# A change to a kernel

A Trainium2 kernel in Tile. Each change is traced through the code before it is run; then its result is given, and at the end why.

## The inputs

From the reference program:

~~~python
D_MODEL = 2048
BATCH = 1
SEQ = 512
DEPTH = 1
MIX_WIDTH = D_MODEL
CONV_WIDTH = MIX_WIDTH // 2
CONV_GROUP = 128
CONV_KSIZE = 3
HEAD_DIM = 128
N_HEADS = (MIX_WIDTH - CONV_WIDTH) // HEAD_DIM
N_KV = 2
GROUP_R = N_HEADS // N_KV
ATTN_WIDTH = N_HEADS * HEAD_DIM
KV_WIDTH = N_KV * HEAD_DIM
CMP_BLOCK = 32
CMP_STRIDE = 16
CMP_HIDDEN = 2 * HEAD_DIM
SEL_BLOCK = 64
SEL_TOP_N = 16
WINDOW = 512
Q_BLOCK = 128
ROPE_THETA = 10000.0
D_FF = -(-8 * D_MODEL // (3 * 256)) * 256
IN_WIDTH = 3 * CONV_WIDTH + ATTN_WIDTH + 6 * KV_WIDTH + 3 * N_HEADS
EPS = 1e-6
NEG_INF = -1e30
FORCE_BONUS = 1e4
kernel_name = 'hymba_conv_nsa_adaln_block'
_drawn_inputs = setup_inputs
def setup_inputs(seed: int = 0) -> dict:
    key = jax.random.key(seed)
    ks = jax.random.split(key, 24)
    f32 = jnp.float32
    L = DEPTH
    def nrm(k, shape, s):
        return jax.random.normal(k, shape, f32) * s
    def gain(k, shape):
        return 1.0 + 0.02 * jax.random.normal(k, shape, f32)
    return {
        'x': nrm(ks[0], (BATCH, SEQ, D_MODEL), 1.0),
        'c': nrm(ks[1], (BATCH, D_MODEL), 1.0),
        'positions': jnp.broadcast_to(jnp.arange(SEQ, dtype=jnp.int32), (BATCH, SEQ)),
        'ada_w': nrm(ks[2], (L, D_MODEL, 6 * D_MODEL), 0.5 * D_MODEL ** -0.5),
        'ada_b': nrm(ks[3], (L, 6 * D_MODEL), 0.01),
        'norm_mix': gain(ks[4], (L, D_MODEL)),
        'norm_ffn': gain(ks[5], (L, D_MODEL)),
        'w_in': nrm(ks[6], (L, D_MODEL, IN_WIDTH), D_MODEL ** -0.5),
        'conv_w': nrm(ks[7], (L, CONV_KSIZE, CONV_WIDTH), CONV_KSIZE ** -0.5),
        'cmp_pe_k': nrm(ks[8], (L, CMP_BLOCK, HEAD_DIM), 0.1),
        'cmp_k_w1': nrm(ks[9], (L, CMP_BLOCK, HEAD_DIM, CMP_HIDDEN), (CMP_BLOCK * HEAD_DIM) ** -0.5),
        'cmp_k_b1': nrm(ks[10], (L, CMP_HIDDEN), 0.01),
        'cmp_k_w2': nrm(ks[11], (L, CMP_HIDDEN, HEAD_DIM), CMP_HIDDEN ** -0.5),
        'cmp_pe_v': nrm(ks[12], (L, CMP_BLOCK, HEAD_DIM), 0.1),
        'cmp_v_w1': nrm(ks[13], (L, CMP_BLOCK, HEAD_DIM, CMP_HIDDEN), (CMP_BLOCK * HEAD_DIM) ** -0.5),
        'cmp_v_b1': nrm(ks[14], (L, CMP_HIDDEN), 0.01),
        'cmp_v_w2': nrm(ks[15], (L, CMP_HIDDEN, HEAD_DIM), CMP_HIDDEN ** -0.5),
        'q_norm': gain(ks[16], (L, HEAD_DIM)),
        'k_norm': gain(ks[17], (L, 3, HEAD_DIM)),
        'out_norm_conv': gain(ks[18], (L, CONV_WIDTH)),
        'out_norm_attn': gain(ks[19], (L, ATTN_WIDTH)),
        'w_out': nrm(ks[20], (L, MIX_WIDTH, D_MODEL), MIX_WIDTH ** -0.5),
        'ffn_w1': nrm(ks[21], (L, D_MODEL, D_FF), D_MODEL ** -0.5),
        'ffn_w3': nrm(ks[22], (L, D_MODEL, D_FF), D_MODEL ** -0.5),
        'ffn_w2': nrm(ks[23], (L, D_FF, D_MODEL), D_FF ** -0.5),
    }
def setup_inputs(seed=0):
    import zlib
    import numpy as np
    out = dict(_drawn_inputs(seed))
    spreads = {}
    factors = {'ada_b': 3.836,
     'norm_mix': 7.184,
     'norm_ffn': 8.0,
     'cmp_pe_k': 8.0,
     'cmp_k_b1': 8.0,
     'cmp_pe_v': 3.921,
     'cmp_v_b1': 64.0,
     'q_norm': 8.0,
     'k_norm': 8.0,
     'out_norm_conv': 24.874,
     'out_norm_attn': 24.633}
    for name, (base, spread) in spreads.items():
        noise = np.random.default_rng([zlib.crc32(name.encode()), seed]).standard_normal(out[name].shape)
        drawn = base * np.exp(spread * noise) if base else spread * noise
        out[name] = __import__('jax').numpy.asarray(drawn.astype(out[name].dtype))
    for name, factor in factors.items():
        out[name] = (out[name] * factor).astype(out[name].dtype)
    return out
~~~

## The kernel

This version passes the check below. Parts that the changes do not touch are left out, as marked.

~~~python
import itertools
from contextlib import ExitStack
import numpy as np
import concourse.bass as bass
import concourse.tile as tile
from concourse import mybir
from concourse._compat import with_exitstack
F32 = mybir.dt.float32
F32R = mybir.dt.float32r
I32 = mybir.dt.int32
AF = mybir.ActivationFunctionType
ALU = mybir.AluOpType
AX = mybir.AxisListType.X
PSUM = bass.MemoryType.PSUM
P = 128
D = 2048
S = 512
NT = S // P
KC = D // P
HD = 128
NH = 8
NKV = 2
R = NH // NKV
FF = 5632
IN_W = 5656
CMP_BLOCK = 32
CMP_STRIDE = 16
NC_ = (S - CMP_BLOCK) // CMP_STRIDE + 1
NP_ = NKV * NC_
EPS = 1e-6
# ... lines 31 to 37 stand in the diff
PI2_C = float(np.float32(2 * np.pi - PI2_A - PI2_B))
ROUND = 1.5 * 2.0 ** 23
PI_IN = 3.1415925
def shape_constants():
    q = np.arange(P)
    ident = np.eye(P, dtype=np.float32)
    causal = np.where(q[None, :] <= q[:, None], 0.0, NEG).astype(np.float32)
    t = np.arange(NT)[None, :, None] * P + q[:, None, None]
    end = np.arange(32)[None, None, :] * CMP_STRIDE + CMP_BLOCK - 1
    seen = (end <= t) & (np.arange(32)[None, None, :] < NC_)
    c01 = seen.astype(np.float32).reshape(P, NT * 32)
    cadd = np.where(seen, 0.0, NEG).astype(np.float32).reshape(P, NT * 32)
    half = np.arange(0, HD, 2, dtype=np.float32) / np.float32(HD)
# ... lines 51 to 57 stand in the diff
    nc = tc.nc
    w_in, ada_w, w_out = a["w_in"][0], a["ada_w"][0], a["w_out"][0]
    w1, w3, w2 = a["ffn_w1"][0], a["ffn_w3"][0], a["ffn_w2"][0]
    x = a["x"][0]
    def pool(name, bufs=1, stack=ctx, **kw):
        return stack.enter_context(tc.tile_pool(name=name, bufs=bufs, reuse_waits="tile", **kw))
    cp = pool("const")
    def rings(stack, raw, split):
        return (pool("raw", raw, stack=stack), pool("hi", split, stack=stack), pool("lo", split, stack=stack))
    latest = {}
    def note(what):
        latest[what] = nc.cur_bb.bb.instructions[-1]
# ... lines 70 to 74 left out
    def load_split(ring, src, ko, n, raw=None):
        m = ko * n
        if raw is None:
# ... lines 78 to 80 left out
        nc.scalar.copy(hi[:, :m], raw[:, :m])
# ... lines 82 to 85 left out
    def mm3(ps, lhs, rhs, first, last):
        nc.tensor.matmul(ps, lhs[0], rhs[1], start=first, stop=False)
        nc.tensor.matmul(ps, lhs[1], rhs[0], start=False, stop=False)
        nc.tensor.matmul(ps, lhs[0], rhs[0], start=False, stop=last)
    def weave(work, side, n):
        due = 0.0
        for _ in work:
            due += n
            while due >= 1:
                next(side, None)
                due -= 1
        for _ in side:
            pass
    def rows(w, k0, ko, c0, n):
        return w[k0 * P:(k0 + ko) * P, c0:c0 + n].rearrange("(k p) n -> p k n", p=P)
    def parts():
        hi = act.tile([P, S], F32R, tag="ahi", name="ahi")
        lo = act.tile([P, S], F32R, tag="alo", name="alo")
        return hi, lo
    def rsqrt(dst, ss, width):
        nc.scalar.activation(dst, ss, AF.Sqrt, scale=1.0 / width, bias=eps_t)
        nc.vector.reciprocal(dst, dst)
    ring = rings(ctx, 4, 3)
    accp = pool("acc", 1)
    xy = pool("xy", 4)
    act_ = ExitStack()
    act = pool("act", KC, stack=act_)
    def big():
        return xy.tile([P, D], F32, tag="xy", name="xy")
    st0 = ExitStack()
    sp = pool("start", 1, stack=st0)
    cT = cp.tile([P, KC], F32, name="cT")
    nc.sync.dma_start(cT, a["c"].rearrange("b (p k) -> p (b k)", p=P))
    nc.scalar.activation(cT, cT, AF.Silu)
    xts = []
    for i in range(NT):
        xt = big()
# ... lines 123 to 129 stand in the diff
    o = 2 * P + 2 * NT * 32
    inv, ones = const[:, o:o + HD // 2], const[:, o + HD // 2:o + HD // 2 + P]
    eps_t = cp.tile([P, 1], F32, name="eps_t")
    nc.vector.memset(eps_t, EPS)
    ROWS = {"norm_mix": KC, "norm_ffn": KC, "out_norm_conv": 8, "conv_w": 24, "out_norm_attn": 8}
    nrow = sum(ROWS.values())
    NB6 = 6 * KC
    cols = cp.tile([P, nrow], F32, name="cols")
    bcol = cp.tile([P, NB6], F32, name="bcol")
    gsc = cp.tile([P, 2, KC], F32, name="gsc")
    shf = cp.tile([P, 2, KC], F32, name="shf")
    gac = cp.tile([P, KC], F32, name="gac")
    gfc = cp.tile([P, KC], F32, name="gfc")
    gts = cp.tile([P, NT, 3 * NH], F32, name="gts")
    ada_v = ada_w.rearrange("(p k) n -> p k n", k=KC)
    def ada_steps(ring, width, c0, n, bias=False):
        acc = accp.tile([P, 512], F32, tag="acc0", name="acc0")[:, :n]
        step = min(width // n, KC)
        yield acc
        if bias:
            nc.gpsimd.memset(acc, 0.0)
            nc.sync.dma_start(acc[0:1, :], a["ada_b"][:, c0:c0 + n])
        for k0 in range(0, KC, step):
            raw = ring.tile([P, width], F32, tag="araw", name="araw")
            rv = raw[:, :step * n].rearrange("p (k n) -> p k n", k=step)
            nc.sync.dma_start(rv, ada_v[:, k0:k0 + step, c0:c0 + n])
            for k in range(k0, k0 + step):
                w, s = rv[:, k - k0, :], cT[:, k:k + 1]
                if k == 0 and not bias:
                    nc.vector.tensor_scalar(acc, w, s, None, op0=ALU.mult)
                else:
                    nc.vector.scalar_tensor_tensor(acc, w, s, acc, op0=ALU.mult, op1=ALU.add)
            yield
    def ada(*args, **kw):
        steps = ada_steps(*args, **kw)
        acc = next(steps)
        for _ in steps:
            pass
        return acc
    def column_sums(psum_tile, acc):
        ps = psum_tile()
        for c in range(4):
            cs = slice(c * P, (c + 1) * P)
            nc.tensor.transpose(ps[:, cs], acc[:, cs], ident)
        return ps.rearrange("p (c q) -> p c q", c=4)
    def ada_cols(psum_tile, acc, which, m, k0, n):
        ps = column_sums(psum_tile, acc)
        d = (gsc if m else shf)[:, which, k0:k0 + n]
        b0 = (which * 3 + m) * KC + k0
        nc.vector.reduce_sum(d, ps, axis=AX)
        nc.vector.tensor_add(d, d, bcol[:, b0:b0 + n])
        if m:
            g0 = at[("norm_mix", "norm_ffn")[which]] + k0
            nc.vector.scalar_tensor_tensor(d, d, 1.0, cols[:, g0:g0 + n], op0=ALU.add, op1=ALU.mult)
    spare = []
    def sums_stream():
        jobs = [(lambda acc, n=n: gate_cols(acc, n, 0, gac), 2 * D + n * 512) for n in range(4)]
        for j in range(8):
            m = 1 - j % 2
            jobs.append((lambda acc, m=m, j=j: ada_cols(main if j == 7 else aux, acc, 1, m, j // 2 * 4, 4), (3 + m) * D + j // 2 * 512))
        at_job, late = 0, None
        for e, (turn_, c0) in enumerate(jobs):
            acc = accp.tile([P, 512], F32, tag=f"acc{e % 2}", name=f"acc{e % 2}")
            for k in range(KC):
                w = spare[0]()
                with tc.issue_after(latest["load"]):
                    nc.sync.dma_start(w, ada_v[:, k, c0:c0 + 512])
                with tc.issue_after(latest["lo"]):
                    if k:
                        nc.vector.scalar_tensor_tensor(acc, w, cT[:, k:k + 1], acc, op0=ALU.mult, op1=ALU.add)
                    else:
# ... lines 201 to 206 stand in the diff
    def gate_steps(temp, lag):
        for n in range(4):
            acc = accp.tile([P, 512], F32, tag="acc0", name="acc0")
            for k in range(KC):
                w = temp() if k else acc
                with tc.issue_after(latest["load"]):
                    nc.sync.dma_start(w, ada_v[:, k, 5 * D + n * 512:5 * D + (n + 1) * 512])
                for _ in range(lag // 2):
                    yield
                with tc.issue_after(latest["hi"]):
                    nc.scalar.activation(w, w, AF.Copy, scale=cT[:, k:k + 1])
                if k:
                    nc.gpsimd.dma_start(acc, w, accum_op=ALU.add)
# ... lines 220 to 244 stand in the diff
        if k0 >= KC:
            return
# ... lines 247 to 273 stand in the diff
            ps = column_sums(aux, acc)
        d = mod[:, :, k0:k0 + STEP]
        b = bcol.rearrange("p (b k) -> p b k", k=KC)[:, 0:2, k0:k0 + STEP]
        nc.vector.reduce_sum(d, ps.rearrange("p (m c) q -> p m c q", m=2), axis=AX)
        nc.vector.scalar_tensor_tensor(d, d, 1.0, b, op0=ALU.mult, op1=ALU.add)
        g = cols[:, at["norm_mix"] + k0:at["norm_mix"] + k0 + STEP]
        nc.vector.scalar_tensor_tensor(d[:, 1, :], d[:, 1, :], 1.0, g, op0=ALU.add, op1=ALU.mult)
    first = start_steps(0)
    vrow = sp.tile([nrow, P], F32, name="vrow")
    brow = sp.tile([NB6, P], F32, name="brow")
    at, r0 = {}, 0
# ... lines 285 to 291 left out
    for dst, src, n in ((cols, vrow, nrow), (bcol, brow, NB6)):
        ps = aux()
        nc.tensor.transpose(ps[:, :n], src, ident[:n, :n])
        nc.vector.tensor_copy(dst, ps[:, :n])
    dgs = []
    for i in range(NT):
        xt = xts[i]
        ss = sp.tile([P, 1], F32, name=f"ss{i}")
        sh = sp.tile([P, 2], F32, name=f"sh{i}")
        for m in range(2):
            junk = sp.tile([P, D // 2], F32, tag="junk", name="junk")
            nc.scalar.activation(junk, xt[:, m * D // 2:(m + 1) * D // 2], AF.Square, accum_out=sh[:, m:m + 1])
        nc.vector.tensor_add(ss, sh[:, 0:1], sh[:, 1:2])
        rsqrt(ss, ss, D)
        dg = sp.tile([P, P], F32, name=f"dg{i}")
        nc.vector.tensor_scalar(dg, ident, ss, None, op0=ALU.mult)
        dgs.append(dg)
    for _ in range(4):
# ... lines 310 to 321 stand in the diff
    for k in range(KC):
        ps = aux()
        for i in range(NT):
            nc.tensor.matmul(ps[:, i * P:(i + 1) * P], xts[i][:, k * P:(k + 1) * P], dgs[i], start=True, stop=True)
        t = act.tile([P, S], F32, tag="alo", name="xnT")
        nc.scalar.copy(t, ps)
        xnT.append(t)
# ... lines 329 to 342 stand in the diff
            for k in range(k0, k0 + n):
                nc.scalar.activation((hT[k][0], hs[k - k0])[j], xnT[k], AF.Identity, scale=mod[:, 1, k:k + 1],
                                     bias=mod[:, 0, k:k + 1])
# ... lines 346 to 352 stand in the diff
                token += [(c0, dst, ends[ends.index(k0 + n) - 1], k, []) for k in range(ends[ends.index(k0 + n) - 1], k0 + n, 2)]
        later = iter(token)
        def split_next():
            for c0, _, _, k, to in itertools.islice(later, 1):
                to.append(start_split(k, c0, 512))
        for j in range(2):
            for c in range(4):
                cs = slice(c * P, (c + 1) * P)
                for kk in range(n):
                    hi, lo = hT[k0 + kk]
                    if j:
                        nc.tensor.matmul(ps_kv[c], w[0][:, kk, cs], lo, start=False, stop=k0 + kk == KC - 1)
                    else:
                        nc.tensor.matmul(ps_kv[c], w[1][:, kk, cs], hi, start=k0 + kk == 0, stop=False)
                        nc.tensor.matmul(ps_kv[c], w[0][:, kk, cs], hi, start=False, stop=False)
                if j or c % 2:
# ... lines 369 to 376 stand in the diff
            if ka < kb:
                continue
            ks = range(ka, k0 + n)
            ws = []
            for d0, _, _, _, to in token:
                if d0 == c0:
                    while not to:
                        split_next()
                    ws += to
            for i in range(NT):
                ps = aux()
                tok = slice(i * P, (i + 1) * P)
                for k in ks:
                    mm3(ps, [h[:, tok] for h in hT[k]], [t[:, k % 2, :] for t in ws[(k - ks[0]) // 2]],
                        k == ks[0], k == ks[-1])
                note("columns")
                if i == 1:
                    split_next()
                if k0 == 0:
                    nc.scalar.copy(dst[:, i, :], ps)
# ... lines 397 to 413 stand in the diff
    qT = [qp.tile([P, R, S], F32, name=f"qT{g}") for g in range(NKV)]
    kT = [[qp.tile([P, S], F32, name=f"kT{b}{g}") for g in range(NKV)] for b in range(2)]
    vv = [qp.tile([P, NT, NKV * HD], F32, name=f"vv{b}") for b in range(2)]
    v4 = [qp.tile([P, R * HD], F32, name=f"v4{g}") for g in range(NKV)]
    kcT = qp.tile([P, NKV * 32], F32, name="kcT")
    for g in range(NKV):
        nc.gpsimd.memset(v4[g], 0.0)
    nc.gpsimd.memset(kcT, 0.0)
    rp_ = ExitStack()
    rp = pool("rope", 1, stack=rp_, side="right")
    rt = pool("ropet", 1, stack=rp_, side="right")
# ... lines 425 to 429 left out
    ag = pool("angle", 1, stack=ag_, side="right")
# ... lines 431 to 434 left out
    ends = a["positions"][:, CMP_BLOCK - 1::CMP_STRIDE].rearrange("b n -> n b")
    for g in range(NKV):
        nc.sync.dma_start(posi[g * NC_:(g + 1) * NC_, NT:NT + 1], ends, allow_slow_non_contiguous=True)
# ... lines 438 to 441 left out
    for i in range(NT + 1):
        nc.vector.tensor_scalar(ang[:, 0, i, :], inv, pos[:, i:i + 1], None, op0=ALU.mult)
    nc.vector.tensor_scalar(kk_[:, 0], ang[:, 0], 1.0 / (2 * np.pi), 0.25, op0=ALU.mult, op1=ALU.add)
    nc.vector.tensor_scalar(kk_[:, 1], ang[:, 0], 1.0 / (2 * np.pi), None, op0=ALU.mult)
    nc.vector.tensor_scalar(kk_, kk_, ROUND, ROUND, op0=ALU.add, op1=ALU.subtract)
    nc.vector.tensor_copy(ang[:, 1], ang[:, 0])
    for part in (PI2_A, PI2_B, PI2_C):
        nc.vector.scalar_tensor_tensor(ang, kk_, -part, ang, op0=ALU.mult, op1=ALU.add)
    nc.vector.tensor_scalar(ang[:, 0], ang[:, 0], np.pi / 2, None, op0=ALU.add)
# ... lines 451 to 456 left out
    for name, m, t0, t1, n in (("q", 0, 0, NT, P), ("c", 1, NT, NT + 1, NP_), ("s", 2, 0, NT, P), ("w", 3, 0, NT, P)):
        f = SCALE if name == "q" else 1.0
        for h in range(2):
            d, e = slice(h * 64, h * 64 + 64), slice(64 - h * 64, 128 - h * 64)
            nt = t1 - t0
            gd = gains[:n, m, None, d].to_broadcast([n, nt, 64])
# ... lines 463 to 485 left out
    def take_q(g, i, ps):
        u = normed_rope(ps.rearrange("p (h d) -> p h d", h=R), R, "q", i)
        pt = aux()
# ... lines 489 to 491 left out
    def take_kv(b, i, src):
        nc.scalar.copy(vv[b][:, i, :], src[:, NKV * HD:])
        u = normed_rope(src[:, :NKV * HD].rearrange("p (g d) -> p g d", g=NKV), NKV, "sw"[b], i)
        pt = aux()
# ... lines 496 to 499 left out
    def token_block(w, c0, lhs, order, pst):
        for j in range(0, KC, 2):
            ws = load_split(ring, rows(w, order[j], 2, c0, 512), 2, 512)
            for i in range(NT):
                tok = slice(i * P, (i + 1) * P)
# ... lines 505 to 511 left out
    def compress():
# ... lines 513 to 517 left out
        for m in range(2):
            pt = aux()
# ... lines 520 to 543 left out
        for l in range(0, CMP_BLOCK, 4):
# ... lines 545 to 550 left out
            for ll in range(4):
                for m in range(2):
                    nc.tensor.matmul(ph[at_m[m], 0:256], bl[m][:, l % 8 + ll, :, :].rearrange("p g n -> p (g n)"),
                                     rvs[m][:, ll, :], start=l + ll == 0, stop=l + ll == CMP_BLOCK - 1,
                                     skip_group_check=True)
# ... lines 556 to 563 left out
        for h in range(2):
            pt = aux()
# ... lines 566 to 575 left out
        pt = aux()
# ... lines 577 to 601 left out
        for c0, take in ((CKW, lambda i, ps: take_kv(1, i, ps)), (CQ + 512, lambda i, ps: take_q(1, i, ps))):
# ... lines 603 to 613 left out
    for _ in range(2):
# ... lines 615 to 657 left out
        nc.vector.reduce_max(mx, sc, axis=AX)
        nc.vector.tensor_sub(sc, sc, mx[:, :, None].to_broadcast([P, R, 32]))
        nc.scalar.activation(sc, sc, AF.Exp)
        nc.vector.reduce_sum(mx, sc, axis=AX)
# ... lines 662 to 665 left out
    def cmp_turn(g, i, o):
        pt = aux()
# ... lines 668 to 683 left out
        return ap_.tile([P, S], F32, tag="pr", name="pr", bufs=6)
# ... lines 685 to 729 left out
    def head_turn(g, i, o):
        pt = aux()
# ... lines 732 to 735 left out
    def conv(c):
        pst = [main() for _ in range(3)]
        for k in range(0, KC, 2):
# ... lines 739 to 751 left out
            for b in (1, 2, 0):
                for kk in range(2):
                    s = slice((kk * 3 + b) * P, (kk * 3 + b + 1) * P)
                    mm3(pst[b], [hi[:, s], lo[:, s]], hT[k + kk], k + kk == 0, k + kk == KC - 1)
# ... lines 756 to 758 left out
        u, cc = both[:, 0:S], both[:, S:2 * S]
        nc.scalar.copy(cc, pst[1])
        nc.vector.tensor_mul(u, pst[2], cc)
        y = yv[0, c // 4][:, c % 4, :]
        nc.vector.tensor_scalar(y, u, cw(2), None, op0=ALU.mult)
        nc.vector.scalar_tensor_tensor(y[:, 1:], u[:, :S - 1], cw(1), y[:, 1:], op0=ALU.mult, op1=ALU.add)
        nc.vector.scalar_tensor_tensor(y[:, 2:], u[:, :S - 2], cw(0), y[:, 2:], op0=ALU.mult, op1=ALU.add)
        nc.vector.tensor_mul(y, y, pst[0])
        yield
        sq, rs = (cc, u) if c < 7 else [tp.tile([P, 512], F32, tag="t", name="t") for _ in range(2)]
        nc.scalar.activation(sq, y, AF.Square)
        ps = (main if c == 7 else aux)()
        nc.tensor.matmul(ps, ones, sq, start=True, stop=True)
        rsqrt(rs, ps, P)
        gain = cols[:, at["out_norm_conv"] + c:at["out_norm_conv"] + c + 1]
        nc.vector.scalar_tensor_tensor(y, y, gain, rs, op0=ALU.mult, op1=ALU.mult)
    wring = pool("aring", 4, stack=at_)
    early = itertools.cycle([yv[m, 1][:, c, :] for c in range(4) for m in range(2)])
    rest = []
    def convs():
        spare[:] = [lambda: next(early)]
        last = iter(())
        for c in range(8):
            if c == 4:
                spare[:] = [lambda: wring.tile([P, 512], F32, tag="araw", name="araw")]
            steps_ = conv(c)
            for k in range(KC // 2):
                next(steps_)
                if k in (0, 2):
                    next(last, None)
                for _ in range(2 + k % 2):
                    next(stream, None)
                yield
            last = steps_
        rest.append(last)
    weave(convs(), attention_steps(), 0.68)
# ... lines 795 to 808 stand in the diff
        def block(f, l):
            return w[f * P:(f + 1) * P, l * 1024:(l + 1) * 1024]
        def load_w(n, b, p, k):
            W[b, p, k] = new_w(n)
            nc.sync.dma_start(W[b, p, k], block(groups[b][1][k], 1 if p == 3 else 0))
        loads = {"t": t_loads, "w": [], **g_loads}
        for b, (top, _) in enumerate(groups):
# ... lines 816 to 822 stand in the diff
                while q in loads and begun[q] < len(loads[q]) and n < most:
                    m = begun[q]
                    if m >= room[q] and where[loads[q][m - room[q]][0]] > done:
                        break
                    loads[q][m][1](m)
                    begun[q] += 1
                    n += 1
        def w_split(i):
            b, p, k = steps[i]
            wt = W[b, 3 if p == 7 else p, k] if p in (3, 7, 2) else T[b, k]
            hi = ring[1].tile([P, 1024], F32R, tag="hi", name="whi")
            lo = ring[2].tile([P, 1024], F32R, tag="lo", name="wlo")
            nc.scalar.copy(hi, wt)
            note("o_hi")
            nc.vector.tensor_sub(lo, wt, hi.bitcast(F32))
            note("o_lo")
            split_w[i] = hi, lo
            top, low = groups[b][0][k], groups[b][1][k]
            more_ = {1: (top, 1), 5: (low, 1), 6: (low, 0), 3: (top, 1)}.get(p)
            if more_:
                nc.gpsimd.dma_start(wt, block(*more_), accum_op=ALU.add)
        def a_split(i):
            b, p, k = steps[i]
            g0, g1 = G0[b, k], G1[b, k]
            if p == 5:
                U[b, k] = sums.tile([P, HS], F32, tag="u", name="u")
                nc.vector.tensor_sub(U[b, k], g1[:, half[1]], g0[:, half[1]])
            elif p in (6, 3):
                src = (g0 if p == 6 else g1)[:, half[0]]
                nc.vector.scalar_tensor_tensor(U[b, k], U[b, k], -1.0, src, op0=ALU.mult, op1=ALU.subtract)
            elif p == 7:
                nc.vector.tensor_sub(g0[:, half[0]], g0[:, half[0]], g0[:, half[1]])
            src = {1: g0[:, half[0]], 7: g0[:, half[0]], 2: g1[:, half[0]], 4: g1[:, half[1]]}.get(p)
            if src is None:
                src = U[b, k]
            hi = parts_.tile([P, HS], F32R, tag="phi", name="phi")
            lo = parts_.tile([P, HS], F32R, tag="plo", name="plo")
            nc.scalar.copy(hi, src)
            nc.vector.tensor_sub(lo, src, hi.bitcast(F32))
            split_a[i] = hi, lo
        def multiply(i):
            b, p, k = steps[i]
            n_k = len(groups[b][0])
            chain = "x" if p in (1, 6, 7, 4) else "y"
            begins = p in (1, 5, 2) and k == 0
            ends_ = p in (4, 3, 2) and k == n_k - 1
# ... lines 869 to 881 stand in the diff
        for _ in range(4):
            start_loads(-1, 1, ("g0", "t", "g1"))
        for i in range(2):
            a_split(i)
            w_split(i)
        for i, (b, p, k) in enumerate(steps):
            chain = "x" if p in (1, 6, 7, 4) else "y"
            busy = [id(ps) for ps in banks.get(chain, ())]
            while reads and (k == 0 and any(id(r[3]) in busy for r in reads)):
                read(*reads.pop(0))
            if i + 2 < len(steps):
# ... lines 893 to 895 left out
            if reads:
                read(*reads.pop(0))
            multiply(i)
            hook(b, p, k)
        while reads:
            read(*reads.pop(0))
# ... lines 902 to 906 left out
    hst = ExitStack()
    hc1 = pool("hC1", 1, stack=hst, side="right")
    hC = {1: hc1.tile([P, HK, S], F32R, name="hC1")}
    wxp = pool("wraw", 3, stack=gst)
    xsp = pool("xsum", 5, stack=gst)
    pap = pool("parts", 6, stack=gst)
    tp = pool("tmp", 4, stack=gst)
    gap = pool("gact", 1, stack=gst)
    ga = gap.tile([P, D], F32, name="ga")
    tsp = pool("tsum", 6, stack=gst)
    wyp = pool("wraw2", 2, stack=gst)
    yst = ExitStack()
    yp = pool("y2", 1, stack=yst, side="right")
    y2 = yp.tile([P, NT, D], F32, name="y2")
# ... lines 921 to 952 left out
    def modulated(i, j, c, bank):
        if (i, j) not in A:
            A[i, j] = big().rearrange("p (k t) -> p k t", k=HK)
        for k in (c, c + 2):
            ps = bank()
            with tc.issue_after(latest["mm"]):
# ... lines 959 to 962 left out
            for e in range(2):
                f = j * HK + k + e
                nc.scalar.activation(A[i, j][:, k + e, :], ps[:, half[e]], AF.Identity, scale=gsc[:, 1, f:f + 1],
# ... lines 966 to 968 left out
    def o_read(b, p, e, ps):
        i, n = where_of(p, e)
        cs = slice(n * 512, (n + 1) * 512)
        y = y2[:, i, cs]
        if b and p == 4:
            t = tp.tile([P, 512], F32, tag="t", name="t")
            nc.vector.tensor_mul(t, ps, ga[:, cs])
            nc.vector.tensor_add(y, y, t)
            turns.append((i, n))
        elif b and p in LAST:
            nc.vector.tensor_add(y, ps, y)
            scales.append((i, n))
        elif not b and p in FIRST:
            nc.scalar.copy(y, ps)
# ... lines 983 to 985 left out
    def scaled():
        i, n = scales.pop(0)
        cs = slice(n * 512, (n + 1) * 512)
        nc.vector.tensor_mul(y2[:, i, cs], y2[:, i, cs], ga[:, cs])
        nc.gpsimd.dma_start(y2[:, i, cs], x[i * P:(i + 1) * P, cs], accum_op=ALU.add)
        turns.append((i, n))
    def o_hook(b, p, k):
        if (b, p, k) == (0, 1, 0):
            with tc.issue_after(latest["o_hi"]), tc.issue_after(latest["o_lo"]):
                next(rest[0])
        if (b, p, k) == (0, 1, 1):
            with tc.issue_after(latest["o_lo"]):
# ... lines 998 to 1005 stand in the diff
            if k == 0:
                for i in (2, 3):
                    for n in range(2):
                        cs = slice(n * 512, (n + 1) * 512)
                        nc.vector.tensor_mul(y2[:, i, cs], y2[:, i, cs], ga[:, cs])
                        nc.gpsimd.dma_start(y2[:, i, cs], x[i * P:(i + 1) * P, cs], accum_op=ALU.add)
            scaled()
            for _ in range((1, 2, 2, 3)[k]):
                x2_store(*turns.pop(0))
        if b and p == 4:
            if k == 0:
                row_norms(0)
            scaled()
            x2_store(*turns.pop(0))
            if k > 1:
                modulated(0, 0, 4 * k - 8, aux)
                split_half(0, 0, 4 * k - 8)
    products(w_out, o_groups, ((1, 5, 6, 3, 7, 2, 4), (1, 5, 6, 3, 2, 7, 4)), 1,
             lambda n: (ring[0] if n % 9 in (0, 2, 4, 6) else wxp if n % 9 < 6 else wyp).tile([P, 1024], F32, tag="raw", name="raw"), {"t": 6, "w": 9},
             oT_, [((b, 4, k), lambda n, b=b, k=k: load_ot(b, k)) for b in range(2) for k in range(4)],
             o0, o1, {}, pap, xsp, o_read, o_hook)
    gst.close()
    ust = ExitStack()
    hcp = pool("hC", 1, stack=ust)
    hC.update({p: hcp.tile([P, HK, S], F32R, name=f"hC{p}") for p in (2, 3, 4, 5)})
    for c in (0, 4):
        modulated(0, 1, c, aux)
        split_half(0, 1, c)
    A[1, 1] = big().rearrange("p (k t) -> p k t", k=HK)
    while turns:
        x2_store(*turns.pop(0))
# ... lines 1037 to 1061 left out
    def product(ps, wt, p, first, last):
# ... lines 1063 to 1065 left out
        for k in range(HK):
            nc.tensor.matmul(ps[:, HS:], wt[1][:, ks[k]], hC[p][:, k, 0:HS], start=False, stop=last and k == HK - 1,
                             skip_group_check=True)
# ... lines 1069 to 1114 left out
    def strassen_steps(u):
        o = {}
        h1, h2 = slice(0, HS), slice(HS, S)
        def add(to, x, y):
# ... lines 1119 to 1167 left out
    order, late = [], None
    for u in range(NU):
# ... lines 1170 to 1175 left out
        if late:
            order.append(late)
            late = None
        if u < PLAIN:
            order += new[2:]
        elif u == NU - 1:
            order += last_steps(new)[1]
        else:
            order += new[2:-1]
            late = new[-1]
    begun = set()
    def begin(u):
        if u < NU and u not in begun:
            begun.add(u)
            got = blocks(u)
            for s in order:
                if s["u"] == u:
                    s["o"]["b"] = got
    def prepare(n, what):
        if n >= len(order):
            return
        s = order[n]
        if what == "sum":
            begin(s["u"])
            s["sum"]()
# ... lines 1201 to 1203 left out
    lead = {id(t): 3 if t["p"] != 4 else 2 if t is order[-1] else 5 for t in order}
    for n in range(3):
        prepare(n, "sum")
    for n in range(2):
        prepare(n, "split")
    prepare(2, "split")
    for s in order[:3]:
        s["mm"](s, (0,))
    for j in range(2):
        for c in (0, 4):
            modulated(1, j, c, (aux, main)[c // 4])
            split_half(1, j, c)
    yst.close()
    hcp2 = pool("hC67", 1, stack=ust)
    hC.update({p: hcp2.tile([P, HK, S], F32R, name=f"hC{p}") for p in (6, 7)})
    dp = pool("up", 2, stack=ust)
# ... lines 1220 to 1225 stand in the diff
                prepare(m, "sum")
        if n + 5 < len(order):
            begin(order[n + 5]["u"])
        if n > 2:
            prepare(n + 2, "split")
        if n < 4 * PLAIN:
            h_sums(n)
        s["mm"](s, (1,) if n < 3 else (0, 1)) if n < 4 * PLAIN else s["mm"](s)
        if 0 < n < 3:
            prepare(n + 2, "split")
# ... lines 1236 to 1268 stand in the diff
    g_loads = {"g0": [((b, 7, k), lambda n, b=b, k=k: load_g(G0, 0, b, k)) for b, k in every_k],
               "g1": [((b, 4, k), lambda n, b=b, k=k: load_g(G1, 1, b, k)) for b, k in every_k]}
    def d_read(b, p, e, ps):
        i, n = where_of(p, e)
        cs = slice(n * 512, (n + 1) * 512)
        y = y2[:, i, cs]
        if b + 1 == len(GROUPS) and p in LAST:
            t = tp.tile([P, 512], F32, tag="t", name="t")
            if p == 4:
                nc.vector.tensor_mul(t, ps, gf[:, cs])
                nc.vector.tensor_add(y, y, t)
            else:
                nc.vector.tensor_add(t, ps, y)
                nc.vector.tensor_mul(y, t, gf[:, cs])
                nc.gpsimd.dma_start(y, xd[n][:, i, :], accum_op=ALU.add)
            nc.sync.dma_start(out[0, i * P:(i + 1) * P, cs], y)
        elif b == 0 and p in FIRST:
            nc.scalar.copy(y, ps)
# ... lines 1287 to 1294 stand in the diff
                    cs = slice(n * 512, (n + 1) * 512)
                    nc.vector.tensor_mul(y2[:, i, cs], y2[:, i, cs], gf[:, cs])
# ... lines 1297 to 1303 stand in the diff
def kernel(**inputs):
    import concourse.bacc as bacc
    from concourse.bass_utils import run_bass_kernel_spmd
    nc = bacc.Bacc("TRN2", target_bir_lowering=False, num_devices=1)
    arrays, args = {}, {}
    given = {name: np.ascontiguousarray(inputs[name]) for name in INS}
    given["shape_const"] = shape_constants()
    for name, v in given.items():
        arrays[f"in_{name}"] = v
        args[name] = nc.dram_tensor(f"in_{name}", v.shape, mybir.dt.from_np(v.dtype), kind="ExternalInput").ap()
    out = nc.dram_tensor("out_0", (1, S, D), F32, kind="ExternalOutput").ap()
# ... lines 1315 to 1318 left out
~~~

## The check

Each version is built for the chip and then run in the instruction-level simulator with its race detector on. The run must end, and the outputs must be finite and agree with the reference within bounds. A version can fail by a data race, a semaphore race, a deadlock, NaN or inf, wrong values, a read of memory that it has not written, or a refusal by the build. The simulator fills memory that was never written with NaN and refuses most reads of bytes that still belong to an earlier tile. Tile gives a tile its slot at its first write; tiles of one tag take their slots in the order in which the code first writes them, while other ready work may be reordered; a deadlock over slots is found when the kernel is built. The race detector takes semaphore waits and drains, with what follows from them, as order. Queue order serves between TensorE's matmuls and transposes, except in the row-tile case below; on another engine it does not order a compute instruction's write after an earlier compute instruction's read, whatever the distance. It also counts as data races, when nothing orders them, two engines on one PSUM bank and 32-partition quadrant, reads included; two matmuls from different row tiles of one tiling mode into one bank and quadrant; and two Pool instructions in which different Q7 cores both read or both write the same 16 partitions, the cores being counted from each operand's start partition. A wait on an engine's compute instruction covers its earlier compute instructions. Most reads of SBUF or PSUM bytes last written under another tensor's name are refused, padding included.

## Change 1, to the kernel above

~~~diff
--- before.py
+++ after.py
@@ -31,7 +31,7 @@
 NEG = -1e30
 SCALE = HD ** -0.5
 CQ, CKC, CVC, CKS, CKW = 3072, 4096, 4352, 4608, 5120
-CGL = IN_W - P
+CGL = IN_W - 32
 SIGN = (1, 1, -1, -1)
 PI2_A = 6.28125
 PI2_B = float(np.float32(np.floor((2 * np.pi - PI2_A) * 2.0 ** 20) / 2.0 ** 20))
@@ -51,7 +51,8 @@
     inv = (1.0 / (np.float32(10000.0) ** half)).astype(np.float32)
     inv = np.broadcast_to(inv, (P, HD // 2))
     ones = np.ones((P, P), np.float32)
-    return np.ascontiguousarray(np.concatenate([ident, causal, cadd, c01, inv, ones], axis=1), np.float32)
+    fold = np.tile(np.eye(32, dtype=np.float32), (4, 1))
+    return np.ascontiguousarray(np.concatenate([ident, causal, cadd, c01, inv, ones, fold], axis=1), np.float32)
 CONST_W = 2 * P + 2 * NT * 32 + HD // 2 + P
 @with_exitstack
 def block_kernel(ctx: ExitStack, tc: tile.TileContext, a: dict, out: bass.AP):
@@ -123,7 +124,9 @@
         nc.sync.dma_start(xt, x[i * P:(i + 1) * P, :])
         xts.append(xt)
     const = cp.tile([P, CONST_W], F32, name="const")
-    nc.sync.dma_start(const, a["shape_const"])
+    nc.sync.dma_start(const, a["shape_const"][:, :CONST_W])
+    fold = sp.tile([P, 32], F32, name="fold")
+    nc.sync.dma_start(fold, a["shape_const"][:, CONST_W:])
     ident, causal = const[:, 0:P], const[:, P:2 * P]
     cadd = const[:, 2 * P:2 * P + NT * 32].rearrange("p (i n) -> p i n", i=NT)
     c01 = const[:, 2 * P + NT * 32:2 * P + 2 * NT * 32].rearrange("p (i n) -> p i n", i=NT)
@@ -201,6 +204,8 @@
                         nc.vector.tensor_scalar(acc, w, cT[:, k:k + 1], None, op0=ALU.mult)
                 if late and k == 2:
                     late[0](late[1])
+                    if e == 4:
+                        gate_out(0, gac, aux, late[1])
                 yield
             late = turn_, acc
         late[0](late[1])
@@ -220,25 +225,31 @@
                 for _ in range(lag - lag // 2):
                     yield
             gate_cols(acc, n, 1, gfc)
+        gate_out(1, gfc, main, acc)
     def gate_cols(acc, n, which, to):
         ps = column_sums((aux, main)[which], acc)
         b0 = (which * 3 + 2) * KC + 4 * n
         d, b = to[:, 4 * n:4 * n + 4], bcol[:, b0:b0 + 4]
         nc.vector.tensor_reduce(d, ps, axis=AX, op=ALU.add, negate=SIGN[n] < 0)
         (nc.vector.tensor_add if SIGN[n] > 0 else nc.vector.tensor_sub)(d, d, b)
-    def gate_rows(row, col, tile_of, temp):
-        for n in range(4):
-            ps = tile_of()
-            for c in range(4):
-                dg = temp.tile([P, P], F32, tag="dg", name="dg", bufs=2)
-                nc.vector.tensor_scalar(dg, ident, col[:, 4 * n + c:4 * n + c + 1], None, op0=ALU.mult)
-                nc.tensor.matmul(ps[:, c * P:(c + 1) * P], ones, dg, start=True, stop=True)
-            nc.scalar.copy(row[:, n * 512:(n + 1) * 512], ps)
+    dram = ctx.enter_context(tc.tile_pool(name="spill", bufs=1, space=bass.MemoryType.DRAM))
+    grow = [dram.tile([1, D], F32, name=f"grow{n}") for n in range(2)]
+    def gate_out(which, col, psum_tile, acc):
+        ps = psum_tile()
+        nc.tensor.transpose(ps[:KC, :P], col, ident)
+        gt = acc[:KC, 0:P]
+        nc.vector.tensor_copy(gt, ps[:KC, :P])
+        nc.gpsimd.dma_start(grow[which].rearrange("o (k p) -> (o k) p", p=P), gt)
+    def gate_in(which, row):
+        nc.sync.dma_start(row, grow[which].to_broadcast([P, D]))
     pp = pool("ps", 4, space=PSUM)
     main = lambda: pp.tile([P, S], F32, tag="main", name="main")
     aux = lambda: pp.tile([P, S], F32, tag="aux", name="aux")
-    aring = pool("araw", 11, stack=st0)
-    STEP, SHARE = 2, 6
+    aring = pool("araw", 8, stack=st0)
+    STEP, SHARE = 2, 4
+    cz = sp.tile([P, KC, 32], F32, name="cz")
+    nc.gpsimd.memset(cz, 0.0)
+    nc.vector.tensor_copy(cz[:, :, 0:1], cT[:, :, None])
     mod = cp.tile([P, 2, KC], F32, name="mod")
     mix_v = ada_v[:, :, 0:2 * D].rearrange("p k (m n) -> p k m n", m=2)
     def start_steps(k0):
@@ -247,27 +258,29 @@
         n = STEP * P
         e = k0 // STEP % 2
         acc = accp.tile([P, 512], F32, tag=f"acc{e}", name=f"acc{e}")
-        if k0:
-            acc2 = sp.tile([P, 512], F32, tag="acc2", name="acc2", bufs=2)
-        by_act = range(SHARE if k0 else 0)
+        by_array = range(SHARE if k0 else 0)
+        raws, pr = [], aux() if k0 else None
         for ka in range(0, KC, 2):
             raw = aring.tile([P, 2, 512], F32, tag="araw", name="araw")
             for m in range(2):
                 nc.sync.dma_start(raw[:, :, m * n:(m + 1) * n], mix_v[:, ka:ka + 2, m, k0 * P:k0 * P + n])
             for k in range(ka, ka + 2):
                 w, s = raw[:, k - ka, :], cT[:, k:k + 1]
-                if k in by_act:
-                    to = acc if k == 0 else acc2 if k == 1 else w
-                    nc.scalar.activation(to, w, AF.Copy, scale=s)
-                    if to is w:
-                        nc.gpsimd.tensor_add(acc2, acc2, w)
+                if k in by_array:
+                    raws.append(w)
+                    if k % 4 < 3:
+                        continue
+                    with tc.issue_after(latest["columns"]):
+                        for j, v in enumerate(raws):
+                            nc.tensor.matmul(pr[32 * j:32 * j + 32, :], cz[:, k - 3 + j, :], v, start=k < 4,
+                                             stop=k + 1 == SHARE, skip_group_check=True)
+                    raws = []
                 elif k == 0:
                     nc.vector.tensor_scalar(acc, w, s, None, op0=ALU.mult)
                 else:
-                    nc.vector.scalar_tensor_tensor(acc, w, s, acc, op0=ALU.mult, op1=ALU.add)
+                    nc.vector.scalar_tensor_tensor(acc, w, s, pr if k == SHARE and k0 else acc, op0=ALU.mult, op1=ALU.add)
             yield
         if k0:
-            nc.gpsimd.tensor_add(acc, acc, acc2)
             yield
             yield
         with tc.issue_after(latest["columns"]):
@@ -310,12 +323,14 @@
         next(first)
     ENDS = ((CKS, (0, 2, 4, 8, 12, 16)), (CQ, (0, 2, 6, 10, 14, 16)))
     def start_load(k, c0, n):
-        if c0 in (CKC, CGL):
+        if c0 == CKC:
             return load(ring, rows(w_in, k, STEP, c0, n), STEP, n)
         raw = aring.tile([P, 2, 512], F32, tag="araw", name="araw")
         nc.sync.dma_start(raw, rows(w_in, k, STEP, c0, n))
         return raw.rearrange("p k n -> p (k n)")
-    loaded = {c0: start_load(0, c0, n) for c0, n in ((CKC, 512), (CGL, P), (CKS, 512), (CQ, 512))}
+    loaded = {c0: start_load(0, c0, 512) for c0 in (CKC, CKS, CQ)}
+    wg = sp.tile([P, KC, 32], F32, name="wg")
+    nc.sync.dma_start(wg, rows(w_in, 0, KC, CGL, 32))
     def start_split(k, c0, n):
         return load_split(ring, None, STEP, n, start_load(k, c0, n) if k else loaded[c0])
     xnT = []
@@ -329,14 +344,15 @@
     note("columns")
     ksv, q0 = [big().rearrange("p (i n) -> p i n", i=NT) for _ in range(2)]
     raw_kv = big().rearrange("p (m g n) -> p m g n", m=2, g=NKV)
-    hT = []
+    hT, hF = [], []
     ps_kv = [main() for _ in range(4)]
     ps_gl = aux()
     for _ in first:
         pass
     def start_columns(k0):
         n = STEP
-        hs = [sp.tile([P, S], F32, tag="h", name="h", bufs=2) for _ in range(n)]
+        hs = [sp.tile([P, S], F32, tag="h", name="h", bufs=4) for _ in range(n)]
+        hF.extend(hs)
         for k in range(k0, k0 + n):
             hT.append(parts())
         for j in range(2):
@@ -346,7 +362,6 @@
                 if j:
                     nc.vector.tensor_sub(hT[k][1], hs[k - k0], hT[k][0].bitcast(F32))
         w = start_split(k0, CKC, 512)
-        wg = start_split(k0, CGL, P)
         token = []
         for (c0, ends), dst in zip(ENDS, (ksv, q0)):
             if k0 + n in ends:
@@ -369,8 +384,11 @@
                     note("columns")
                     yield
             split_next()
-        for kk in range(n):
-            mm3(ps_gl, [t[:, kk, :] for t in wg], hT[k0 + kk], k0 + kk == 0, k0 + kk == KC - 1)
+        if k0 + n in (4, 8, 12, 16):
+            for j in range(4):
+                k = k0 + n - 4 + j
+                nc.tensor.matmul(ps_gl[32 * j:32 * j + 32, :], wg[:, k, :], hF.pop(0), start=k < 4, stop=k >= KC - 4,
+                                 skip_group_check=True)
         note("columns")
         yield
         for c0, dst, ka, kb, _ in token:
@@ -397,17 +415,19 @@
                 else:
                     nc.vector.tensor_add(dst[:, i, :], ps, dst[:, i, :])
                 yield
+    ahead = itertools.chain.from_iterable(start_steps(k) for k in range(STEP, KC, STEP))
     for k0 in range(0, KC, STEP):
-        weave(start_columns(k0), start_steps(k0 + STEP), 14 / (7 + 4 * sum(k0 + STEP in ends for _, ends in ENDS)))
+        n = 10 if k0 in (0, 10) else 12 if k0 < 10 else 2
+        weave(start_columns(k0), itertools.islice(ahead, n), n / (7 + 4 * sum(k0 + STEP in ends for _, ends in ENDS)))
     for m in range(2):
         for g in range(NKV):
             (nc.vector.tensor_copy if g else nc.scalar.copy)(raw_kv[:, m, g, :], ps_kv[m * NKV + g])
-    gl = sp.tile([P, S], F32, tag="h", name="gl", bufs=2)
-    nc.scalar.activation(gl[96:P, :], ps_gl[96:P, :], AF.Sigmoid)
+    gl = sp.tile([P, S], F32, tag="h", name="gl", bufs=4)
+    nc.scalar.copy(gl, ps_gl)
     for i in range(NT):
         pt = aux()
-        nc.tensor.transpose(pt[:, 0:32], gl[96:P, i * P:(i + 1) * P], ident[96:P, 96:P])
-        nc.vector.tensor_copy(gts[:, i, :], pt[:, 8:32])
+        nc.tensor.matmul(pt[:, 0:32], gl[:, i * P:(i + 1) * P], fold, start=True, stop=True)
+        nc.scalar.activation(gts[:, i, :], pt[:, 8:32], AF.Sigmoid)
     st0.close()
     qk = ExitStack()
     qp = pool("qkv", 1, stack=qk)
@@ -795,14 +815,13 @@
     at_.close()
     qk.close()
     act_.close()
-    dram = ctx.enter_context(tc.tile_pool(name="spill", bufs=1, space=bass.MemoryType.DRAM))
     xd = [dram.tile([P, NT, 512], F32, name=f"xd{n}") for n in range(4)]
     gd = [dram.tile([P, S], F32, name=f"gd{f}") for f in range(FF // P)]
     HS, HK = S // 2, KC // 2
     half = [slice(0, HS), slice(HS, S)]
     BLOCK = {1: (0, 0), 2: (0, 0), 5: (1, 1), 7: (1, 1), 6: (0, 1), 3: (0, 1), 4: (1, 0)}
     FIRST, LAST = (1, 5, 6, 4), (2, 7, 3, 4)
-    def products(w, groups, order, flip, new_w, room, T, t_loads, G0, G1, g_loads, parts_, sums, read, hook):
+    def products(w, groups, order, flip, new_w, room, T, t_loads, G0, G1, g_loads, parts_, sums, read, hook, begun=None):
         steps = [(b, p, k) for b, (top, _) in enumerate(groups) for p in order[b] for k in range(len(top))]
         where = {s: i for i, s in enumerate(steps)}
         W, U, split_w, split_a, banks, reads = {}, {}, {}, {}, {}, []
@@ -816,7 +835,7 @@
             for p in (3, 2):
                 for k in range(len(top)):
                     loads["w"].append(((b, 7 if p == 3 else 2, k), lambda n, b=b, p=p, k=k: load_w(n, b, p, k)))
-        begun = {q: 0 for q in loads}
+        begun = {q: (begun or {}).get(q, 0) for q in loads}
         def start_loads(done, most, which=("g0", "t", "g1", "w")):
             for q in which:
                 n = 0
@@ -869,13 +888,19 @@
             if begins:
                 make = main if (chain == "x") == (b % 2 == flip) else aux
                 banks[chain] = [make() for _ in range(4)]
-            wt, at_k = split_w.pop(i), split_a.pop(i)
+            if i == len(steps) - 2:
+                return
+            at_once = (i - 1, i) if i == len(steps) - 1 else (i,)
             for e, ps in enumerate(banks[chain]):
                 tok = slice((e // 2) * P, (e // 2 + 1) * P)
                 cs = slice((e % 2) * 512, (e % 2 + 1) * 512)
-                for m, (l, r) in enumerate(((0, 1), (1, 0), (0, 0))):
-                    nc.tensor.matmul(ps, at_k[l][:, tok], wt[r][:, cs], start=begins and m == 0, stop=ends_ and m == 2,
-                                     skip_group_check=True)
+                for j in at_once:
+                    wt, at_k = split_w[j], split_a[j]
+                    for m, (l, r) in enumerate(((0, 1), (1, 0), (0, 0))):
+                        nc.tensor.matmul(ps, at_k[l][:, tok], wt[r][:, cs], start=begins and m == 0,
+                                         stop=ends_ and j == i and m == 2, skip_group_check=True)
+            for j in at_once:
+                del split_w[j], split_a[j]
             note("mm")
             if k == n_k - 1:
                 reads.extend((b, p, e, ps) for e, ps in enumerate(banks[chain]))
@@ -998,8 +1023,8 @@
                 next(stream, None)
         if (b, p, k) == (0, 7, 0):
             next(rest[0], None)
-        if (b, p, k) == (0, 7, 2):
-            gate_rows(ga, gac, main, tp)
+        if (b, p, k) == (0, 6, 0):
+            gate_in(0, ga)
         if b and p == 2:
             scaled()
         if b and p == 7:
@@ -1220,6 +1245,18 @@
     t2p = pool("t2", 1, stack=ust)
     gtp = pool("gate", 1, stack=ust)
     gate = gate_steps(lambda: gtp.tile([P, 512], F32, tag="graw", name="graw"), 4)
+    GROUPS, at0 = [], 0
+    for n in (6, 6, 5, 5):
+        GROUPS.append((range(at0, at0 + n), range(at0 + n, at0 + 2 * n)))
+        at0 += 2 * n
+    GM = 6
+    T, G0, G1 = {}, {}, {}
+    rings_g = {}
+    def load_g(to, j, b, k):
+        to[b, k] = rings_g[j].tile([P, S], F32, tag=f"g{j}", name=f"g{j}")
+        nc.sync.dma_start(to[b, k], gd[GROUPS[b][j][k]])
+    last_1 = max(n for n, s in enumerate(order) if s["p"] == 1)
+    early = 0
     for n, s in enumerate(order):
         for m in range(n + 5, n + 1, -1):
             if m < len(order) and lead[id(order[m])] == m - n:
@@ -1236,33 +1273,28 @@
         s["post"](s)
         if n >= 8 * PLAIN:
             next(gate, None)
+        if n == last_1:
+            hst.close()
+            rings_g[0] = pool("gtop", GM + 1, side="right")
+            for early in range(1, GM + 1):
+                load_g(G0, 0, 0, early - 1)
     for _ in gate:
         pass
     ust.close()
-    hst.close()
-    GROUPS, at0 = [], 0
-    for n in (6, 6, 5, 5):
-        GROUPS.append((range(at0, at0 + n), range(at0 + n, at0 + 2 * n)))
-        at0 += 2 * n
-    GM = 6
     pap = pool("parts", 6)
-    rgp = pool("graw", GM + 1)
+    rings_g[1] = pool("graw", GM + 1)
     xsp = pool("xsum", GM + 1)
     wxp = pool("wraw", 5)
     yp = pool("y2", 1)
     y2 = yp.tile([P, NT, D], F32, name="y2")
     gf = yp.tile([P, D], F32, name="gf")
     tp = pool("tmp2", 4)
-    T, G0, G1 = {}, {}, {}
     def load_t(b, k):
         pair = big()
         for e in range(min(2, len(GROUPS[b][0]) - k)):
             T[b, k + e] = pair[:, e * 1024:(e + 1) * 1024]
             f = GROUPS[b][0][k + e]
             nc.sync.dma_start(T[b, k + e], w2[f * P:(f + 1) * P, 0:1024])
-    def load_g(to, j, b, k):
-        to[b, k] = rgp.tile([P, S], F32, tag=f"g{j}", name=f"g{j}")
-        nc.sync.dma_start(to[b, k], gd[GROUPS[b][j][k]])
     every_k = [(b, k) for b, (top, _) in enumerate(GROUPS) for k in range(len(top))]
     t_loads = [((b, 4, min(k + 1, len(top) - 1)), lambda n, b=b, k=k: load_t(b, k))
                for b, (top, _) in enumerate(GROUPS) for k in range(0, len(top), 2)]
@@ -1287,8 +1319,8 @@
         else:
             nc.vector.tensor_add(y, ps, y)
     def d_hook(b, p, k):
-        if (b, p, k) == (0, 1, 1):
-            gate_rows(gf, gfc, aux, tp)
+        if (b, p, k) == (1, 1, 0):
+            gate_in(1, gf)
         if (b, p, k) == (len(GROUPS) - 1, 7, 0):
             for i in (2, 3):
                 for n in range(2):
@@ -1297,7 +1329,7 @@
                     nc.gpsimd.dma_start(y2[:, i, cs], xd[n][:, i, :], accum_op=ALU.add)
     products(w2, GROUPS, ((1, 5, 6, 3, 7, 2, 4),) * 4, 0,
              lambda n: (ring[0] if n % 9 in (0, 2, 4, 6) else wxp).tile([P, 1024], F32, tag="raw", name="raw"),
-             {"t": 4, "w": 9, "g0": GM + 1, "g1": GM + 1}, T, t_loads, G0, G1, g_loads, pap, xsp, d_read, d_hook)
+             {"t": 4, "w": 9, "g0": GM + 1, "g1": GM + 1}, T, t_loads, G0, G1, g_loads, pap, xsp, d_read, d_hook, {"g0": early})
 INS = ["x", "c", "positions", "ada_w", "ada_b", "norm_mix", "norm_ffn", "w_in", "conv_w", "cmp_pe_k", "cmp_k_w1",
        "cmp_k_b1", "cmp_k_w2", "cmp_pe_v", "cmp_v_w1", "cmp_v_b1", "cmp_v_w2", "q_norm", "k_norm", "out_norm_conv",
        "out_norm_attn", "w_out", "ffn_w1", "ffn_w3", "ffn_w2"]
~~~

### Trace

1. The diff, in order.
 - `CGL = IN_W - 32`; `shape_constants` gains `fold` ([128, 32]), loaded into a tile in `sp`.
 - `sums_stream` and `gate_steps` call `gate_out`, and `gate_rows` goes. Gate rows pass through DRAM tiles `grow0/1` and return by `gate_in`.
 - `aring` shrinks from 11 to 8 buffers and `SHARE` from 6 to 4. `cz` is new.
 - `start_steps` sends the first four k to TensorE, into an `aux` bank `pr`, instead of ScalarE and GpSimd.
 - Gate logits: one tile `wg`, unsplit fp32 matmuls into four quadrants of `ps_gl`, then a fold matmul and Sigmoid. Tag `h` has 4 buffers.
 - The weave takes slices of one chained generator `ahead`.
 - `products` joins its last two multiplies and takes `begun`.
 - `hst` closes early, and pool `gtop` loads `g0` ahead.
 - The two gate hooks move.

2. The `fold` constant. `CONST_W` is 256 + 256 + 64 + 128 = 704, and the concatenated array is 736 wide. `[:, :CONST_W]` and `[:, CONST_W:]` give 704 and 32 columns, matching their tiles. The `ones` slice inside `const` does not move. This closes.

3. `start_steps` on the array. For k0 = 2, k = 0, 1, 2 append to `raws` and continue. At k = 3 four matmuls use `cz[:, 0..3, :]` as [128, 32] stationary operands, writing `pr[0:32]`, `[32:64]`, `[64:96]` and `[96:128]`. Could one `start` clear another's result? The Trainium skill's PSUM page makes the zero region one bank times the quadrants written, so each start clears only its own. All four contract over 128 rows, so they are column tiles of one row tile. Every partition of `pr` is written.
 `cz` is zeroed by GpSimd, then column 0 is set to `cT` by VectorE. Row 32j of `pr` therefore holds the partition sum for k = j and the other rows are zero. At k = 4 the VectorE instruction reads `w` from SBUF and `pr` from PSUM, one PSUM tensor input, and writes `acc` for the first time. `column_sums` later adds over partitions, so the total is unchanged. The operand and value questions close.

4. Gate logits. CGL + 32 = IN_W, so `wg` keeps the last 32 columns, of which 8:32 are the 24 gates. At k0 + n = 4, `hF` holds four tiles and tag `h` has four slots; all four are popped. Trips at 8, 12 and 16 repeat this, starting at k < 4 and stopping at k >= 12. The fold matmul adds the four quadrants, and Sigmoid follows the full sum. This closes, provided `hs` carries valid data, which depends on `mod`.

5. Who writes `mod` before `start_columns` reads it? The reader is `nc.scalar.activation(..., xnT[k], AF.Identity, scale=mod[:, 1, k:k + 1], bias=mod[:, 0, k:k + 1])`. It stands before the first yield of `start_columns`. The writer is the tail of `start_steps(k0)`: `d = mod[:, :, k0:k0 + STEP]` and `nc.vector.reduce_sum(d, ...)`, after its last yield.
 Yields per generator with k0 > 0: the `ka` loop makes 8 trips with one yield each, then `if k0:` yields twice, making 10. The tail runs only when an eleventh item is asked for.

6. Run the weave by hand. `first` is exhausted explicitly, so `mod[:, :, 0:2]` is written. For k0 = 0, n = 10 and the side is `itertools.islice(ahead, 10)`. `weave` calls `next(side, None)` and finally `for _ in side: pass`, and an islice with stop 10 hands out 10 items without asking for another. So `ahead` stands at the second yield after the `ka` loop of `start_steps(2)`. Its `column_sums` and `reduce_sum` into `mod[:, :, 2:4]` have not been emitted.

7. For k0 = 2, `for _ in work` advances `start_columns(2)` before any side item. Its first segment emits the activations for k = 2 and k = 3, reading `mod[:, 1, 2:3]` and `mod[:, 0, 2:3]`. Could an earlier line fill these bytes? `mod` is a single tile of the const pool, no memset of it is printed, and `start_steps(0)` covers only columns 0:2. Could Tile move the later write forward? Its dependency for a read traced before the write is write-after-read, which keeps the write behind. The removed code passed `start_steps(k0 + STEP)` itself as the side, and `weave` ran it to its end including the tail. That completion was the guarantee lost.

8. Middle and last trips. Totals after k0 = 2, 4, 6, 8 are 22, 34, 46, 58, against 21, 31, 41, 51 needed; these suffice. After 10 the total is 68 against 61. After 12 it is 70, where `start_steps(14)` needs the 71st request, so columns 14:16 are also read too soon. The miss occurs twice, each time by one item.

9. The remaining places.
 - `gate_out` in `sums_stream` runs at e = 4, k = 2, after the fourth gate job's `gate_cols`; it reuses that job's `acc` while job 4 uses the other tag. The transpose gives [16, 128] and the DMA writes 2048 floats of `grow`, before `gate_in` in code order.
 - `multiply` returns at the second-last step, keeping its splits, and the last step multiplies both and deletes them; `reads` are added there.
 - `begun={"g0": 7 - 1}` matches the six preloaded `G0` entries. Whether all six `gd` tiles are stored by then rests on left-out lines.
 - `hst` closes after the last p = 1 multiply; its right-side neighbour `yst` is already closed.

10. Forecast. The most certain fault is the read of `mod` columns 2 and 3 before any write, on every schedule because the trace itself puts the read first. These bytes were never written, so the simulator holds NaN there. The failure is best named as a read of unwritten memory, with NaN on the way as its other face.

Verdict before the run: it reads memory that it has not written, or goes out of bounds (chance of passing: 6 in 100).

### Result

The version read memory that it had not written, or went out of bounds.

~~~text
RuntimeError: Attempt to read data for sbuf tensor mod_116 (id: 22) accessed memory that's uninitialized
~~~

## Trying a fix

Steps 5 to 8 already found this fault: `mod_116` is the tile `mod`, whose columns 2 and 3 `start_columns(2)` reads while `start_steps(2)` still lacks its eleventh request. By the same count, columns 14 and 15 lack request 71. The line `n = 10 if k0 in (0, 10) else ...` must supply one request more.

~~~diff
--- before.py
+++ after.py
@@ -418,5 +418,5 @@
     ahead = itertools.chain.from_iterable(start_steps(k) for k in range(STEP, KC, STEP))
     for k0 in range(0, KC, STEP):
-        n = 10 if k0 in (0, 10) else 12 if k0 < 10 else 2
+        n = 11 if k0 in (0, 10) else 12 if k0 < 10 else 2
         weave(start_columns(k0), itertools.islice(ahead, n), n / (7 + 4 * sum(k0 + STEP in ends for _, ends in ENDS)))
     for m in range(2):
~~~

The request totals become 11, 23, 35, 47, 59, 70 and 72, against the 11, 21, 31, 41, 51, 61 and 71 needed, so each tail writes its columns of `mod` before they are read. No tile is added; one load of `start_steps(4)` moves ahead of `start_columns(2)`, a small risk for the eight `araw` slots. The larger risk is a second fault behind the first, such as the early close of `hst`, which rests on left-out lines. Chance of passing: 83 in 100.

The patched version passed the check.

The run confirms that `mod` is now written before it is read; the patched version was not run on a chip. The patch cures the fault and gives up nothing of the change. The extra item at k0 = 10 was not needed. The forecast's "72" is only what the slices allow: the chain ends at request 71. Its "one load" is one tile filled by two DMAs, and later trips shift too.

## Why change 1 failed

The rule comes from the code: `itertools.islice(ahead, n)` makes at most n requests, and a generator's tail runs only on the request after its last yield. Before the change the side was `start_steps(k0 + STEP)` itself, and `weave` ran it to its end, tail included. In the failing version the late write stays behind the earlier read, so a chip would scale and shift `hT` with stale SBUF bytes and compute wrong values; not run.

The trace in hindsight. Steps 5 to 7 decided it, by the true cause. One slip is in step 7, which gives "`mod[:, 1, 2:3]` and `mod[:, 0, 2:3]`" for both k = 2 and k = 3; k = 3 reads columns 3:4. Recounted, step 8 holds, and its second miss, columns 14:16, stood in the failing version; the patched version does not have it. Step 9's doubt whether the `gd` tiles were stored rested on left-out lines; those lines are the same in the patched version, which passed.

To carry over. When a whole generator used as a side stream is replaced by counted slices of a chain, count the yields and check that the request after each generator's last yield is made before the code that reads what its tail writes.
